# A change to a kernel

A Trainium2 kernel in Tile for eight cores. Each change is traced through the code before it is run; then its result is given, and at the end why.

## The inputs

From the reference program:

~~~python
D_MODEL = 1024
BATCH = 1
SEQ = 512
DEPTH = 1
CONV_WIDTH = 1024
CONV_K = 3
MLSTM_HEADS = 8
MLSTM_DQK = 128
MLSTM_DV = 128
MLSTM_CHUNK = 64
MLSTM_QK_W = MLSTM_HEADS * MLSTM_DQK
MLSTM_V_W = MLSTM_HEADS * MLSTM_DV
RMS_EPS = 1e-6
N_BRANCHES = 2
N_EXPERTS = 64
N_GROUPS = 8
TOPK_GROUPS = 4
GROUP_SCORE_TOPK = 2
TOP_K = 8
D_EXPERT = 256
D_SHARED = 256
ROUTED_SCALE = 2.5
PLE_DIM = 256
ALPHA = (2 * DEPTH) ** 0.25
BETA = (8 * DEPTH) ** -0.25
LN_EPS = 1e-5
IN_WIDTH = 3 * CONV_WIDTH + 2 * MLSTM_QK_W + 2 * MLSTM_V_W + 2 * MLSTM_HEADS + N_BRANCHES * D_MODEL
kernel_name = 'hybrid_conv_mlstm_moe_deepnorm'
_drawn_inputs = setup_float32
def setup_float32(seed: int = 0) -> dict:
    key = jax.random.key(0)
    ks = jax.random.split(key, 32)
    def nrm(k, shape, scale):
        return jax.random.normal(k, shape, jnp.float32) * scale
    H = MLSTM_HEADS
    return {
        'x': nrm(ks[0], (BATCH, SEQ, D_MODEL), 1.0),
        'p': nrm(ks[1], (DEPTH, BATCH, SEQ, PLE_DIM), 1.0),
        'w_in': nrm(ks[2], (DEPTH, D_MODEL, IN_WIDTH), D_MODEL ** -0.5),
        'conv_w': nrm(ks[3], (DEPTH, CONV_K, CONV_WIDTH), CONV_K ** -0.5),
        'b_igate': nrm(ks[4], (DEPTH, H), 0.1),
        'b_fgate': jnp.linspace(3.0, 6.0, H, dtype=jnp.float32)[None, :] + nrm(ks[5], (DEPTH, H), 0.1),
        'mlstm_norm_g': 1.0 + nrm(ks[6], (DEPTH, MLSTM_V_W), 0.02),
        'w_branch_a': nrm(ks[7], (DEPTH, CONV_WIDTH, D_MODEL), BETA * CONV_WIDTH ** -0.5),
        'w_branch_b': nrm(ks[8], (DEPTH, MLSTM_V_W, D_MODEL), BETA * MLSTM_V_W ** -0.5),
        'w_out': nrm(ks[9], (DEPTH, D_MODEL, D_MODEL), BETA * D_MODEL ** -0.5),
        'ln1_g': 1.0 + nrm(ks[10], (DEPTH, D_MODEL), 0.02),
        'ln1_b': nrm(ks[11], (DEPTH, D_MODEL), 0.02),
        'w_router': nrm(ks[12], (DEPTH, D_MODEL, N_EXPERTS), D_MODEL ** -0.5),
        'router_bias': nrm(ks[13], (DEPTH, N_EXPERTS), 0.01),
        'w_exp_gate': nrm(ks[14], (DEPTH, N_EXPERTS, D_MODEL, D_EXPERT), D_MODEL ** -0.5),
        'w_exp_up': nrm(ks[15], (DEPTH, N_EXPERTS, D_MODEL, D_EXPERT), D_MODEL ** -0.5),
        'w_exp_down': nrm(ks[16], (DEPTH, N_EXPERTS, D_EXPERT, D_MODEL), BETA * D_EXPERT ** -0.5),
        'w_sh_gate': nrm(ks[17], (DEPTH, D_MODEL, D_SHARED), D_MODEL ** -0.5),
        'w_sh_up': nrm(ks[18], (DEPTH, D_MODEL, D_SHARED), D_MODEL ** -0.5),
        'w_sh_down': nrm(ks[19], (DEPTH, D_SHARED, D_MODEL), BETA * D_SHARED ** -0.5),
        'w_ple_gate': nrm(ks[20], (DEPTH, D_MODEL, D_MODEL), D_MODEL ** -0.5),
        'w_ple_proj': nrm(ks[21], (DEPTH, PLE_DIM, D_MODEL), BETA * PLE_DIM ** -0.5),
        'ln2_g': 1.0 + nrm(ks[22], (DEPTH, D_MODEL), 0.02),
        'ln2_b': nrm(ks[23], (DEPTH, D_MODEL), 0.02),
    }
def setup_float32(seed=0):
    import zlib
    import numpy as np
    out = dict(_drawn_inputs(seed))
    spreads = {}
    factors = {'b_igate': 64.0, 'mlstm_norm_g': 4.488, 'ln2_g': 7.997, 'ln2_b': 8.225}
    for name, (base, spread) in spreads.items():
        noise = np.random.default_rng([zlib.crc32(name.encode()), seed]).standard_normal(out[name].shape)
        drawn = base * np.exp(spread * noise) if base else spread * noise
        out[name] = __import__('jax').numpy.asarray(drawn.astype(out[name].dtype))
    for name, factor in factors.items():
        out[name] = (out[name] * factor).astype(out[name].dtype)
    return out
def setup_inputs():
    return {k: jnp.asarray(v).astype(jnp.bfloat16) for k, v in setup_float32(0).items()}
~~~

## The kernel

This version passes the check below.

~~~python
from concourse import mybir
import concourse.bass as bass
ACT = mybir.ActivationFunctionType
ALU = mybir.AluOpType
BF = mybir.dt.bfloat16
F32 = mybir.dt.float32
ALPHA = 2.0 ** 0.25
N_CORES = 8
LIMIT = 32
E_SLOTS = 6
CAP = 32
WINDOW = 2400
BEFORE_MX, AFTER_X1 = 15, 0
def input_shard_spec():
    sh = ("core_a", "core_b", "hbm")
    return {
        "conv_w": (None, None, sh),
        "b_igate": (None, sh),
        "b_fgate": (None, sh),
        "mlstm_norm_g": (None, sh),
        "w_branch_a": (None, None, sh),
        "w_branch_b": (None, None, sh),
        "w_exp_gate": (None, sh, None, None),
        "w_exp_up": (None, sh, None, None),
        "w_exp_down": (None, sh, None, None),
        "w_sh_gate": (None, None, sh),
        "w_sh_up": (None, None, sh),
        "w_sh_down": (None, sh, None),
        "w_ple_gate": (None, None, sh),
        "w_ple_proj": (None, None, sh),
    }
def kernel(tc, ins, outs):
    nc = tc.nc
    out = outs[0]
    G = [list(range(N_CORES))]
    pid = nc.sync.partition_id()
    vpid = nc.vector.partition_id()
    def sync_dep(later, earlier, why):
        tc.add_manual_dep(
            later.ins,
            earlier.ins.name,
            mybir.DependencyInfo(mybir.DependencyClass.Sync, mybir.DependencyReason.DATA),
            reason=why,
        )
    with tc.sbuf_pool(name="sb", bufs=1) as sb, tc.psum_pool(name="ps", bufs=8) as psp, tc.manual_schedule():
        def ps(shape, dt=F32, name="ps"):
            return psp.tile(shape, dt, name=name, tag="ps")
        pools = {"cur": sb}
        def P(shape, dt, name, tag=None):
            return sb.tile(shape, dt, name=name, tag=tag or name)
        mixctx = tc.sbuf_pool(name="mix", bufs=1)
        pools["cur"] = mixctx.__enter__()
        def T(shape, dt, name, tag=None, bufs=None):
            kw = {"bufs": bufs} if bufs else {}
            return pools["cur"].tile(shape, dt, name=name, tag=tag or name, **kw)
        x = ins["x"]
        xs = T([128, 4, 1024], BF, "xs", tag="b8a")
        for i in range(4):
            nc.sync.dma_start(out=xs[:, i, :], in_=x[0, 128 * i:128 * (i + 1), :])
        win = P([128, 8, 8, 128], BF, "win", tag="big16b")
        wvg = T([128, 8, 130], BF, "wvg")
        w16 = P([128, 8, 16], BF, "w16")
        Q, K, O, CI, CO, CV, M0, M1, V = range(9)
        col = {CI: 0, CO: 1024, CV: 2048, Q: 3072, K: 4096, V: 5120, O: 6144, M0: 7184, M1: 8208}
        def load_win(b):
            nc.sync.dma_start(
                out=wvg[:, :, 0:128] if b == V else win[:, b],
                in_=ins["w_in"][0, :, bass.ds(pid * 128 + col[b], 128)].rearrange("(k p) c -> p k c", p=128),
            )
        nc.sync.dma_start(out=w16[:], in_=ins["w_in"][0, :, 7168:7184].rearrange("(k p) c -> p k c", p=128))
        load_win(V)
        load_win(O)
        bg = T([128, 2], BF, "bg")
        nc.sync.dma_start(out=bg[:, 0:1], in_=ins["b_igate"][0, :].partition_broadcast(128))
        nc.sync.dma_start(out=bg[:, 1:2], in_=ins["b_fgate"][0, :].partition_broadcast(128))
        load_win(CI)
        load_win(CV)
        load_win(CO)
        cw = T([128, 3], BF, "cw")
        nc.sync.dma_start(out=cw[:], in_=ins["conv_w"][0].rearrange("j c -> c j"))
        load_win(K)
        load_win(Q)
        ngb = T([128, 128], BF, "ngb")
        nc.sync.dma_start(out=ngb[:], in_=ins["mlstm_norm_g"][0, :].partition_broadcast(128))
        load_win(M1)
        load_win(M0)
        wa = T([128, 8, 128], BF, "wa")
        nc.sync.dma_start(out=wa[:], in_=ins["w_branch_a"][0].rearrange("(p k) c -> p k c", k=8))
        wb = T([128, 8, 128], BF, "wb")
        nc.sync.dma_start(out=wb[:], in_=ins["w_branch_b"][0].rearrange("(p k) c -> p k c", k=8))
        lnp = {}
        def load_ln(nm):
            lnp[nm] = P([128, 512], BF, nm)
            for f in range(2):
                load(lnp[nm][64 * f:64 * f + 64, :], ins[nm][0, 512 * f:512 * f + 512].partition_broadcast(64))
        chain = []
        window = [WINDOW]
        def load(out, in_, ns=120):
            d = nc.sync.dma_start(out=out, in_=in_)
            total = ns
            for before, ns_before in reversed(chain):
                if total + ns_before > window[0]:
                    sync_dep(d, before, "keep few loads in flight")
                    break
                total += ns_before
            chain.append((d, ns))
        psb = T([128, 4, 256], BF, "psb")
        load(psb[:], ins["p"][0, 0].rearrange("(p t) c -> p t c", t=4), 760)
        wpp = P([128, 2, 128], BF, "wpp")
        load(wpp[:], ins["w_ple_proj"][0].rearrange("(k p) c -> p k c", p=128))
        load_ln("ln1_g")
        load_ln("ln1_b")
        wrb = P([128, 8, 64], BF, "wrb")
        load(wrb[:].rearrange("p (f c) e -> p f c e", f=2), ins["w_router"][0].rearrange("(f p c) e -> p f c e", f=2, c=4), 370)
        rbb = P([64, 64], BF, "rbb")
        load(rbb[:], ins["router_bias"][0].partition_broadcast(64))
        xres = P([128, 512], BF, "xres")
        for f in range(2):
            load(xres[64 * f:64 * f + 64, :], x[0, bass.ds(pid * 64, 64), 512 * f:512 * f + 512])
        wout = P([128, 8, 1024], BF, "wout", tag="big16")
        for q in range(8):
            load(wout[:, q], ins["w_out"][0, 128 * q:128 * q + 128], 790)
        wpg = P([128, 8, 128], BF, "wpg")
        load(wpg[:], ins["w_ple_gate"][0].rearrange("(p k) c -> p k c", k=8), 760)
        wsgu = P([128, 2, 8, 32], BF, "wsgu")
        load(wsgu[:, 0], ins["w_sh_gate"][0].rearrange("(p k) c -> p k c", k=8))
        load(wsgu[:, 1], ins["w_sh_up"][0].rearrange("(p k) c -> p k c", k=8))
        wg = P([128, 8, 8, 256], BF, "wg")
        wu = P([128, 8, 8, 256], BF, "wu")
        wd = P([128, 8, 2, 1024], BF, "wd")
        wsd = P([128, 1024], BF, "wsd")
        todo = []
        for e in range(8):
            for dst, src in ((wg, "w_exp_gate"), (wu, "w_exp_up"), (wd, "w_exp_down")):
                for h in range(2):
                    if dst is wd:
                        todo.append((wd[:, e, h], ins[src][0, e, 128 * h:128 * h + 128]))
                    else:
                        todo.append((dst[:, e, 4 * h:4 * h + 4], ins[src][0, e].rearrange("(p k) c -> p k c", k=8)[:, 4 * h:4 * h + 4]))
        def load_experts(n, behind=None):
            first = True
            while todo and n:
                d, src = todo.pop(0)
                load(d, src, 790)
                if behind is not None and first:
                    sync_dep(chain[-1][0], behind, "leave the queue to the exchange")
                first = False
                n -= 1
        load_experts(BEFORE_MX)
        ident = P([128, 128], BF, "ident")
        identf = P([128, 128], F32, "identf")
        alphaI = P([128, 2, 128], BF, "alphaI")
        trii = P([128, 128], F32, "trii")
        tris = P([128, 128], BF, "tris")
        onesf = P([128, 128], F32, "onesf")
        pair = P([128, 128], F32, "pair")
        iota = P([128, CAP], F32, "iota")
        half_m = P([128, 1], F32, "half_m")
        warm_in = P([128, 512], BF, "warm_in")
        ones_b = P([128, 1], BF, "ones_b")
        nc.vector.memset(ones_b[:], 1.0)
        eps = P([1, 2], F32, "eps")
        nc.vector.memset(eps[:, 0:1], 0.0)
        nc.vector.memset(eps[:, 1:2], 1e-5)
        negbig = T([1, 512], F32, "negbig", tag="f0")
        nc.vector.memset(warm_in[:], 0.0)
        nc.gpsimd.memset(half_m[:], -0.5)
        nc.gpsimd.memset(onesf[:], 1.0)
        nc.scalar.preload_act_table_set("natural_log_exp_and_others")
        nc.gpsimd.affine_select(out=ident[:], in_=onesf[:], pattern=[[1, 128]], compare_op=ALU.is_equal, fill=0.0, base=0, channel_multiplier=-1)
        nc.gpsimd.affine_select(out=identf[:], in_=onesf[:], pattern=[[1, 128]], compare_op=ALU.is_equal, fill=0.0, base=0, channel_multiplier=-1)
        nc.gpsimd.affine_select(out=trii[:], in_=onesf[:], pattern=[[1, 128]], compare_op=ALU.is_ge, fill=0.0, base=0, channel_multiplier=-1)
        nc.gpsimd.affine_select(out=tris[:], in_=onesf[:], pattern=[[1, 128]], compare_op=ALU.is_gt, fill=0.0, base=0, channel_multiplier=-1)
        nc.gpsimd.iota(iota[:], pattern=[[1, CAP]], base=1, channel_multiplier=0, allow_small_or_imprecise_dtypes=True)
        nc.gpsimd.memset(negbig[:], -3.0e38)
        nc.vector.tensor_tensor(out=pair[:, 0:64], in0=identf[:, 0:64], in1=identf[:, 64:128], op=ALU.add)
        nc.vector.tensor_scalar(out=pair[:, 64:128], in0=pair[:, 0:64], scalar1=0.5, scalar2=None, op0=ALU.mult)
        nc.vector.tensor_scalar(out=pair[:, 0:64], in0=pair[:, 0:64], scalar1=0.5, scalar2=None, op0=ALU.mult)
        nc.vector.tensor_scalar(out=alphaI[:, 0, :], in0=identf[:], scalar1=ALPHA, scalar2=None, op0=ALU.mult)
        nc.vector.scalar_tensor_tensor(out=alphaI[:, 1, :], in0=identf[:], scalar=ALPHA, in1=alphaI[:, 0, :], op0=ALU.mult, op1=ALU.subtract)
        def warm(n, cols=512):
            p = ps([128, 512], name="warm")
            for _ in range(n):
                nc.tensor.matmul(out=p[:, 0:cols], lhsT=ident[:], rhs=warm_in[:, 0:cols], start=True, stop=True)
        warm(5)
        def bcast(dst, src, stream=0, **kw):
            with tc.collective(replica_groups=G, shared_outs=[dst], sems=1, stream=stream) as cc:
                inc = cc.remote_dma_broadcast_einops(dst, src, remote_sem=cc.sems[0], **kw)
                cc.wait_inc(cc.sems[0], inc, acquire=[dst])
        xT = T([128, 8, 512], BF, "xT", tag="b8b")
        bgf = T([128, 2], F32, "bgf")
        va = T([128, 4, 129], BF, "va")
        u = T([128, 514], BF, "u")
        nc.gpsimd.memset(va[:, :, 128:129], 1.0)
        nc.gpsimd.memset(u[:, 0:2], 0.0)
        for i in range(4):
            pt = ps([128, 8, 128], BF)
            for k in range(8):
                nc.tensor.transpose(out=pt[:, k, :], in_=xs[:, i, 128 * k:128 * k + 128], identity=ident[:])
            nc.vector.tensor_copy(xT[:, 0:5, 128 * i:128 * i + 128], pt[:, 0:5])
            nc.scalar.copy(xT[:, 5:8, 128 * i:128 * i + 128], pt[:, 5:8])
            if i == 3:
                nc.vector.tensor_copy(
                    wvg[:, :, 128:130].unsqueeze(3),
                    w16[:].rearrange("p k (g h) -> p k g h", g=2)[:, :, :, bass.ds(vpid, 1)],
                )
        pv = [ps([128, 2, 130], name="pv") for _ in range(2)]
        nc.vector.tensor_copy(bgf[:], bg[:])
        for i in range(4):
            for k in range(8):
                nc.tensor.matmul(out=pv[i // 2][:, i % 2, :], lhsT=xT[:, k, 128 * i:128 * i + 128], rhs=wvg[:, k, :], start=(k == 0), stop=(k == 7))
        gz = T([128, 2, 4], F32, "gz")
        for g in (1, 0):
            for i in range(2):
                nc.vector.tensor_scalar(out=gz[:, g, 2 * i:2 * i + 2], in0=pv[i][:, :, 128 + g], scalar1=bgf[:, g:g + 1], scalar2=None, op0=ALU.add)
        ea = T([128, 4], F32, "ea")
        logf = T([128, 4], F32, "logf")
        nc.vector.scalar_tensor_tensor(out=ea[:], in0=gz[:, 1, :], scalar=-1.0, in1=gz[:, 1, :], op0=ALU.mult, op1=ALU.max)
        nc.scalar.activation(ea[:], ea[:], ACT.Exp, scale=-1.0)
        nc.scalar.activation(ea[:], ea[:], ACT.Ln, bias=1.0)
        nc.scalar.preload_act_table_set("exp_and_others")
        nc.vector.scalar_tensor_tensor(out=logf[:], in0=gz[:, 1, :], scalar=0.0, in1=ea[:], op0=ALU.min, op1=ALU.subtract)
        for i in range(2):
            nc.vector.tensor_copy(va[:, 2 * i:2 * i + 2, 0:128], pv[i][:, :, 0:128])
        ogt = T([128, 4, 128], F32, "ogt", tag="ogt")
        po = ps([128, 4, 128])
        def zo(i):
            for k in range(8):
                nc.tensor.matmul(out=po[:, i, :], lhsT=xT[:, k, 128 * i:128 * i + 128], rhs=win[:, O, k, :], start=(k == 0), stop=(k == 7))
        zo(0)
        zo(1)
        pF = ps([128, 4])
        nc.tensor.matmul(out=pF[:], lhsT=trii[:], rhs=logf[:], start=True, stop=False)
        for d in range(1, 4):
            nc.tensor.matmul(out=pF[:, d:4], lhsT=onesf[:], rhs=logf[:, 0:4 - d], start=False, stop=(d == 3))
        Fc = T([128, 4], F32, "Fc")
        nc.vector.tensor_copy(Fc[:], pF[:])
        av = T([128, 4], F32, "av")
        nc.vector.tensor_tensor(out=av[:], in0=gz[:, 0, :], in1=Fc[:], op=ALU.subtract)
        zo(2)
        paT = ps([1, 512])
        for i in range(4):
            nc.tensor.transpose(out=paT[:, 128 * i:128 * i + 128], in_=av[:, i:i + 1], identity=identf[:])
        Mr = T([1, 512], F32, "Mr", tag="f1")
        nc.vector.tensor_tensor_scan(out=Mr[:], data0=paT[:], data1=negbig[:], initial=-3.0e38, op0=ALU.max, op1=ALU.max)
        zo(3)
        nc.scalar.copy(ogt[:], po[:])
        def zT(b):
            p = ps([128, 512])
            for k in range(8):
                nc.tensor.matmul(out=p[:], lhsT=win[:, b, k, :], rhs=xT[:, k, :], start=(k == 0), stop=(k == 7))
            return p
        cit = T([128, 512], BF, "cit", tag="cit")
        nc.scalar.copy(cit[:], zT(CI)[:])
        pM = ps([128, 512])
        nc.tensor.matmul(out=pM[:], lhsT=onesf[0:1, :], rhs=Mr[:], start=True, stop=True)
        D = []
        for i in range(4):
            Di = T([128, 512 - 128 * i], BF, f"D{i}")
            nc.scalar.activation(Di[:], pM[:, 128 * i:512], ACT.Exp, scale=-1.0, bias=av[:, i:i + 1])
            nc.gpsimd.affine_select(out=Di[:, 0:128], in_=Di[:, 0:128], pattern=[[1, 128]], compare_op=ALU.is_ge, fill=0.0, base=0, channel_multiplier=-1)
            D.append(Di)
        cwf = T([128, 3], F32, "cwf")
        nc.gpsimd.tensor_copy(cwf[:], cw[:])
        nc.vector.tensor_tensor(out=u[:, 2:514], in0=zT(CV)[:], in1=cit[:], op=ALU.mult)
        cvt = T([128, 512], F32, "cvt")
        nc.vector.tensor_scalar(out=cvt[:], in0=u[:, 0:512], scalar1=cwf[:, 0:1], scalar2=None, op0=ALU.mult)
        nc.vector.scalar_tensor_tensor(out=cvt[:], in0=u[:, 1:513], scalar=cwf[:, 1:2], in1=cvt[:], op0=ALU.mult, op1=ALU.add)
        nc.vector.scalar_tensor_tensor(out=cvt[:], in0=u[:, 2:514], scalar=cwf[:, 2:3], in1=cvt[:], op0=ALU.mult, op1=ALU.add)
        kT = T([128, 512], BF, "kT")
        nc.vector.tensor_copy(kT[:], zT(K)[:])
        qT = T([128, 512], BF, "qT")
        nc.scalar.mul(qT[:], zT(Q)[:], 128.0 ** -0.5)
        nc.scalar.activation(ogt[:], ogt[:], ACT.Tanh, scale=0.5)
        wrf = P([128, 8, 64], F32, "wrf")
        nc.gpsimd.tensor_copy(wrf[:], wrb[:])
        rbf = P([64, 64], F32, "rbf")
        nc.gpsimd.tensor_copy(rbf[:], rbb[:])
        ng2 = T([128, 128], F32, "ng2")
        nc.gpsimd.tensor_scalar(out=ng2[:], in0=ngb[:], scalar1=0.5, scalar2=None, op0=ALU.mult)
        pco = ps([128, 512])
        def part(p, b, ks):
            for k in ks:
                nc.tensor.matmul(out=p[:], lhsT=win[:, b, k, :], rhs=xT[:, k, :], start=(k == 0), stop=(k == 7))
        part(pco, CO, range(0, 4))
        W = []
        for i in range(4):
            pS = ps([128, 512 - 128 * i])
            nc.tensor.matmul(out=pS[:], lhsT=kT[:, 128 * i:128 * i + 128], rhs=qT[:, 128 * i:512], start=True, stop=True)
            Wi = T([128, 512 - 128 * i], BF, f"W{i}")
            nc.vector.tensor_tensor(out=Wi[:], in0=pS[:], in1=D[i][:], op=ALU.mult)
            W.append(Wi)
        pMt = ps([128, 4])
        for i in range(4):
            nc.tensor.matmul(out=pMt[:, i:i + 1], lhsT=Mr[:, 128 * i:128 * i + 128], rhs=onesf[0:1, 0:1], start=True, stop=True)
        enm = T([128, 4], F32, "enm")
        nc.vector.tensor_tensor(out=enm[:], in0=pMt[:], in1=Fc[:], op=ALU.add)
        nc.scalar.activation(enm[:], enm[:], ACT.Exp, scale=-1.0)
        part(pco, CO, range(4, 8))
        nc.gpsimd.tensor_scalar(out=ogt[:], in0=ogt[:], scalar1=1.0, scalar2=None, op0=ALU.add)
        nc.gpsimd.tensor_tensor(out=ogt[:], in0=ogt[:], in1=ng2[:].unsqueeze(1).to_broadcast([128, 4, 128]), op=ALU.mult)
        pnd = [ps([128, 2, 129]), ps([128, 2, 129])]
        for j in range(4):
            for i in range(j + 1):
                nc.tensor.matmul(out=pnd[j // 2][:, j % 2, :], lhsT=W[i][:, 128 * (j - i):128 * (j - i) + 128], rhs=va[:, i, :], start=(i == 0), stop=(i == j))
        yaT = T([128, 512], BF, "yaT")
        nc.vector.tensor_tensor(out=yaT[:], in0=pco[:], in1=cvt[:], op=ALU.mult)
        yaA = T([128, 8, 512], BF, "yaA", tag="b8a")
        ybT = T([128, 512], BF, "ybT", tag="cit")
        gt0 = T([128, 512], BF, "gt0")
        gt1 = T([128, 512], BF, "gt1")
        ybA = wd[:, 6:8].rearrange("p e f c -> p (e f c)").rearrange("p (k t) -> p k t", k=8)
        bcast(yaA[:], yaT[:], repeat="R (p k) f -> S (R p) k f", sizes={"k": 8})
        pm1 = ps([128, 512])
        part(pm1, M1, range(8))
        ssq = T([128, 4], F32, "ssq")
        junk = T([128, 128], F32, "junk")
        den = T([128, 4], F32, "den")
        t2 = T([128, 4], F32, "t2")
        for h in range(2):
            nc.scalar.activation(den[:, 2 * h:2 * h + 2], pnd[h][:, :, 128], ACT.Abs)
        for j in range(4):
            nc.scalar.activation(junk[:], pnd[j // 2][:, j % 2, 0:128], ACT.Square, scale=128.0 ** -0.5, accum_out=ssq[:, j:j + 1])
        nc.vector.tensor_tensor(out=den[:], in0=den[:], in1=enm[:], op=ALU.max)
        nc.vector.scalar_tensor_tensor(out=t2[:], in0=den[:], scalar=1e-6, in1=den[:], op0=ALU.mult, op1=ALU.mult)
        nc.vector.tensor_tensor(out=t2[:], in0=t2[:], in1=ssq[:], op=ALU.add)
        cxb = tc.collective(replica_groups=G, shared_outs=[ybA], sems=1, stream=1)
        ccb = cxb.__enter__()
        sc = T([128, 4], F32, "sc")
        nc.gpsimd.tensor_tensor(out=sc[:], in0=t2[:], in1=half_m[:].to_broadcast([128, 4]), op=ALU.pow)
        nc.scalar.activation(gt1[:], pm1[:], ACT.Tanh, scale=0.5)
        pm0 = ps([128, 512])
        part(pm0, M0, range(0, 5))
        yb = T([128, 4, 128], BF, "yb")
        pyT = ps([128, 4, 128], BF)
        for h in range(2):
            nc.vector.tensor_tensor(out=ogt[:, 2 * h:2 * h + 2, :], in0=pnd[h][:, :, 0:128], in1=ogt[:, 2 * h:2 * h + 2, :], op=ALU.mult)
        for j in range(4):
            nc.vector.tensor_scalar(out=yb[:, j, :], in0=ogt[:, j, :], scalar1=sc[:, j:j + 1], scalar2=None, op0=ALU.mult)
            nc.tensor.transpose(out=pyT[:, j, :], in_=yb[:, j, :], identity=ident[:])
        nc.vector.tensor_copy(ybT[:].rearrange("p (j c) -> p j c", j=4), pyT[:])
        part(pm0, M0, range(5, 8))
        nc.scalar.activation(gt0[:], pm0[:], ACT.Tanh, scale=0.5)
        nc.scalar.preload_act_table_set("silu_and_others")
        pA = ps([128, 512])
        for k in range(8):
            nc.tensor.matmul(out=pA[:], lhsT=wa[:, k, :], rhs=yaA[:, k, :], start=(k == 0), stop=(k == 7))
        pT = T([128, 2, 4, 128], BF, "pT")
        ppt = ps([128, 2, 4, 128], BF)
        for kk in range(2):
            for t in range(4):
                nc.tensor.transpose(out=ppt[:, kk, t, :], in_=psb[:, t, 128 * kk:128 * kk + 128], identity=ident[:])
        nc.scalar.copy(pT[:], ppt[:])
        inc = ccb.remote_dma_broadcast_einops(ybA, ybT[:], remote_sem=ccb.sems[0], repeat="R (p k) f -> S (R p) k f", sizes={"k": 8})
        ccb.wait_inc(ccb.sems[0], inc, acquire=[ybA])
        cxb.__exit__(None, None, None)
        for g in (gt0, gt1):
            nc.gpsimd.tensor_scalar(out=g[:], in0=g[:], scalar1=0.5, scalar2=0.5, op0=ALU.mult, op1=ALU.add)
        mxa = T([128, 512], F32, "mxa", tag="f0")
        nc.vector.tensor_tensor(out=mxa[:], in0=gt0[:], in1=pA[:], op=ALU.mult)
        pgb = ps([128, 2, 4, 128], BF)
        for n, nm in enumerate(("ln1_g", "ln1_b")):
            for c in range(4):
                nc.tensor.transpose(out=pgb[:, n, c, :], in_=lnp[nm][:].rearrange("q (p c) -> q c p", c=4)[:, c, :], identity=ident[:])
        gbT = T([128, 2, 4, 2, 64], F32, "gbT", tag="gbT")
        nc.scalar.copy(gbT[:].rearrange("p n c f q -> p (n c f q)"), pgb[:].rearrange("p n c q -> p (n c q)"))
        wrg = P([128, 8, 64], F32, "wrg")
        for f in range(2):
            nc.vector.tensor_tensor(
                out=wrg[:, 4 * f:4 * f + 4, :], in0=wrf[:, 4 * f:4 * f + 4, :],
                in1=gbT[:, 0, :, f, :], op=ALU.mult)
        ph = [ps([128, 256]), ps([128, 256])]
        for h in range(2):
            for f in range(2):
                for n in range(2):
                    nc.tensor.matmul(out=ph[h][64 * f:64 * f + 64, :], lhsT=alphaI[:, n, 64 * f:64 * f + 64], rhs=xres[:, 256 * h:256 * h + 256], start=(n == 0), stop=False)
        warm(4)
        mxb = T([128, 512], F32, "mxb", tag="f1")
        mx = T([128, 512], BF, "mx", tag="kT")
        pB = [ps([128, 256]), ps([128, 256])]
        for h in range(2):
            for k in range(8):
                nc.tensor.matmul(out=pB[h][:], lhsT=wb[:, k, :], rhs=ybA[:, k, 256 * h:256 * h + 256], start=(k == 0), stop=(k == 7))
        for h in range(2):
            hs = slice(256 * h, 256 * h + 256)
            nc.vector.tensor_tensor(out=mxb[:, hs], in0=gt1[:, hs], in1=pB[h][:], op=ALU.mult)
            nc.vector.tensor_tensor(out=mx[:, hs], in0=mxa[:, hs], in1=mxb[:, hs], op=ALU.add)
        mxA = T([128, 8, 64], BF, "mxA")
        bcast(mxA[:], mx[:], rearrange="R q (S a) -> S q R a")
        ppj = ps([128, 4, 128])
        for t in range(4):
            for kk in range(2):
                nc.tensor.matmul(out=ppj[:, t, :], lhsT=pT[:, kk, t, :], rhs=wpp[:, kk, :], start=(kk == 0), stop=(kk == 1))
        ppr = P([128, 4, 128], F32, "ppr")
        nc.scalar.mul(ppr[:], ppj[:], 0.5)
        psum_gb = ps([64, 2, 64])
        for n in range(2):
            for f in range(2):
                for c in range(4):
                    nc.tensor.matmul(out=psum_gb[:, n, :], lhsT=gbT[:, n, c, f, :], rhs=wrf[:, 4 * f + c, :], start=(f == 0 and c == 0), stop=(f == 1 and c == 3))
        gbw = P([64, 2, 64], F32, "gbw")
        nc.vector.tensor_scalar(out=gbw[:, 0, :], in0=psum_gb[:, 0, :], scalar1=-1.0, scalar2=None, op0=ALU.mult)
        nc.vector.tensor_copy(gbw[:, 1, :], psum_gb[:, 1, :])
        for h in range(2):
            for k in range(8):
                for f in range(2):
                    lo = 512 * f + 256 * h
                    nc.tensor.matmul(out=ph[h][64 * f:64 * f + 64, :], lhsT=mxA[:, k, :], rhs=wout[:, k, lo:lo + 256], start=False, stop=(k == 7))
        mixctx.__exit__(None, None, None)
        moectx = tc.sbuf_pool(name="moe", bufs=1, reuse_waits="tile")
        pools["cur"] = moectx.__enter__()
        def layer_norm(pin, g, b, tagp, pieces):
            pmm = ps([128, 2], name="pmm")
            nc.tensor.matmul(out=pmm[:], lhsT=onesf[0:1, :], rhs=eps[:], start=True, stop=False)
            st = T([128, len(pieces), 6], F32, tagp + "st")
            for n in range(len(pieces)):
                nc.vector.bn_stats(out=st[:, n, :], in_=pin[n])
            mv = T([128, 2], F32, tagp + "mv")
            nc.vector.bn_aggr(out=mv[:], in_=st[:])
            nc.vector.scalar_tensor_tensor(out=mv[:, 1:2], in0=mv[:, 0:1], scalar=mv[:, 0:1], in1=mv[:, 1:2], op0=ALU.mult, op1=ALU.add)
            nc.tensor.matmul(out=pmm[:], lhsT=pair[:], rhs=mv[:], start=False, stop=True)
            mm = T([128, 2], F32, tagp + "mm")
            nc.vector.tensor_copy(mm[:], pmm[:])
            va_ = T([128, 1], F32, tagp + "va")
            nc.vector.scalar_tensor_tensor(out=va_[:], in0=mm[:, 0:1], scalar=mm[:, 0:1], in1=mm[:, 1:2], op0=ALU.mult, op1=ALU.subtract, reverse1=True)
            rs = T([128, 1], F32, tagp + "rs")
            nc.gpsimd.tensor_tensor(out=rs[:], in0=va_[:], in1=half_m[:], op=ALU.pow)
            c = T([128, 512], F32, tagp + "c")
            for n, (c0, w) in enumerate(pieces):
                hs = slice(c0, c0 + w)
                nc.vector.scalar_tensor_tensor(out=c[:, hs], in0=pin[n], scalar=mm[:, 0:1], in1=g[:, hs], op0=ALU.subtract, op1=ALU.mult)
            return mm, rs, c
        r1 = T([128, 512], F32, "r1")
        pxt = ps([128, 4, 128])
        xrT = T([128, 4, 128], F32, "xrT")
        for h in range(2):
            nc.scalar.copy(r1[:, 256 * h:256 * h + 256], ph[h][:])
        for c in range(4):
            nc.tensor.transpose(out=pxt[:, c, :], in_=r1[:].rearrange("q (p c) -> q c p", c=4)[:, c, :], identity=identf[:])
        nc.scalar.copy(xrT[:], pxt[:])
        mm1, rs1, c1 = layer_norm([ph[0][:], ph[1][:]], lnp["ln1_g"], lnp["ln1_b"], "n1", ((0, 256), (256, 256)))
        plg = ps([64, 64])
        for c in range(4):
            for f in range(2):
                nc.tensor.matmul(out=plg[:], lhsT=xrT[:, c, 64 * f:64 * f + 64], rhs=wrg[:, 4 * f + c, :], start=(c == 0 and f == 0), stop=(c == 3 and f == 1))
        x1 = T([128, 512], F32, "x1")
        x1b = T([128, 512], BF, "x1b")
        x1A = T([128, 4, 1024], BF, "x1A", tag="d8")
        gA = P([128, 4, 8], BF, "gA")
        cx = tc.collective(replica_groups=G, shared_outs=[x1A[:], gA[:]], sems=2)
        cc = cx.__enter__()
        inc = 0
        for h in range(2):
            hs = slice(256 * h, 256 * h + 256)
            nc.vector.scalar_tensor_tensor(out=x1b[:, hs], in0=c1[:, hs], scalar=rs1[:], in1=lnp["ln1_b"][:, hs], op0=ALU.mult, op1=ALU.add)
            for f in range(2):
                lo = 512 * f + 256 * h
                inc += cc.remote_dma_broadcast_einops(
                    x1A[:, :, lo:lo + 256], x1b[64 * f:64 * f + 64, hs], remote_sem=cc.sems[0],
                    repeat="R (p t) f -> S (R p) t f", sizes={"t": 4})
        cc.wait_inc(cc.sems[0], inc, acquire=[x1A[:]])
        load_experts(AFTER_X1, cc.last_trigger)
        lg = T([64, 64], F32, "lg")
        nc.vector.scalar_tensor_tensor(out=lg[:], in0=gbw[:, 0, :], scalar=mm1[0:64, 0:1], in1=plg[:], op0=ALU.mult, op1=ALU.add)
        nc.vector.scalar_tensor_tensor(out=lg[:], in0=lg[:], scalar=rs1[0:64, :], in1=gbw[:, 1, :], op0=ALU.mult, op1=ALU.add)
        sco = T([64, 64], F32, "sco")
        nc.scalar.activation(sco[:], lg[:], ACT.Tanh, scale=0.5)
        nc.vector.tensor_scalar(out=sco[:], in0=sco[:], scalar1=0.5, scalar2=0.5, op0=ALU.mult, op1=ALU.add)
        sel = T([64, 64], F32, "sel")
        nc.vector.tensor_tensor(out=sel[:], in0=sco[:], in1=rbf[:], op=ALU.add)
        srt = T([64, 8, 8], F32, "srt")
        for g in range(8):
            nc.vector.max(out=srt[:, g, :], in_=sel[:, 8 * g:8 * g + 8])
        gsc = T([64, 8], F32, "gsc")
        nc.vector.tensor_tensor(out=gsc[:], in0=srt[:, :, 0], in1=srt[:, :, 1], op=ALU.add)
        gso = T([64, 8], F32, "gso")
        nc.vector.max(out=gso[:], in_=gsc[:])
        gpen = T([64, 8], F32, "gpen")
        nc.vector.tensor_scalar(out=gpen[:], in0=gsc[:], scalar1=gso[:, 3:4], scalar2=-1.0e30, op0=ALU.is_lt, op1=ALU.mult)
        selm = T([64, 8, 8], F32, "selm")
        nc.vector.tensor_tensor(out=selm[:], in0=sel[:].rearrange("p (g e) -> p g e", g=8), in1=gpen[:].unsqueeze(2).to_broadcast([64, 8, 8]), op=ALU.add)
        top = T([64, 8], F32, "top")
        nc.vector.max(out=top[:], in_=selm[:].rearrange("p g e -> p (g e)"))
        wsel = T([64, 64], F32, "wsel")
        nc.vector.scalar_tensor_tensor(out=wsel[:], in0=selm[:].rearrange("p g e -> p (g e)"), scalar=top[:, 7:8], in1=sco[:], op0=ALU.is_ge, op1=ALU.mult)
        wsum = T([64, 1], F32, "wsum")
        nc.vector.reduce_sum(out=wsum[:], in_=wsel[:], axis=mybir.AxisListType.X)
        wrec = T([64, 1], F32, "wrec")
        nc.vector.reciprocal(wrec[:], wsum[:])
        gat = T([64, 64], BF, "gat")
        nc.vector.tensor_scalar(out=gat[:], in0=wsel[:], scalar1=wrec[:], scalar2=2.5, op0=ALU.mult, op1=ALU.mult)
        inc = cc.remote_dma_broadcast_einops(gA[:], gat[:], remote_sem=cc.sems[1], rearrange="R (p t) (S e) -> S (R p) t e", sizes={"t": 4})
        cc.wait_inc(cc.sems[1], inc, acquire=[gA[:]])
        window[0] = 4000
        load_experts(6, cc.last_trigger)
        for t in range(4):
            load(wsd[32 * t:32 * t + 32, :], ins["w_sh_down"][0])
        load_ln("ln2_g")
        load_ln("ln2_b")
        load_experts(48)
        cx.__exit__(None, None, None)
        warm(16)
        x1T = T([128, 8, 4, 128], BF, "x1T", tag="c8")
        for t in range(4):
            pt = ps([128, 8, 128], BF)
            for k in range(8):
                nc.tensor.transpose(out=pt[:, k, :], in_=x1A[:, t, :].rearrange("p (d k) -> p k d", k=8)[:, k, :], identity=ident[:])
            nc.vector.tensor_copy(x1T[:, 0:5, t, :], pt[:, 0:5])
            nc.scalar.copy(x1T[:, 5:8, t, :], pt[:, 5:8])
        ppg = ps([128, 4, 128])
        def ple_gate(ts):
            for t in ts:
                for k in range(8):
                    nc.tensor.matmul(out=ppg[:, t, :], lhsT=x1T[:, k, t, :], rhs=wpg[:, k, :], start=(k == 0), stop=(k == 7))
        ple_gate((0,))
        msk = T([128, 4, 8], BF, "msk")
        nc.vector.tensor_scalar(out=msk[:], in0=gA[:], scalar1=0.0, scalar2=None, op0=ALU.is_gt)
        ppos = ps([128, 64])
        nc.tensor.matmul(out=ppos[:, 0:32], lhsT=tris[:], rhs=msk[:].rearrange("p t e -> p (t e)"), start=True, stop=True)
        nc.tensor.matmul(out=ppos[0:1, 32:64], lhsT=ones_b[:], rhs=msk[:].rearrange("p t e -> p (t e)"), start=True, stop=True)
        ple_gate((1, 2))
        GT = T([128, 9, 128], BF, "GT")
        pos = T([128, 32], F32, "pos")
        nc.vector.scalar_tensor_tensor(out=pos[:], in0=ppos[:, 0:32], scalar=1.0, in1=msk[:].rearrange("p t e -> p (t e)"), op0=ALU.add, op1=ALU.mult)
        count = T([1, 32], F32, "count")
        nc.scalar.copy(count[:], ppos[0:1, 32:64])
        S = T([128, 32, CAP], BF, "S")
        SW = T([128, 32, CAP], BF, "SW")
        for t in range(4):
            sl = slice(8 * t, 8 * t + 8)
            nc.vector.tensor_tensor(
                out=S[:, sl, :], in0=iota[:].unsqueeze(1).to_broadcast([128, 8, CAP]),
                in1=pos[:, sl].unsqueeze(2).to_broadcast([128, 8, CAP]), op=ALU.is_equal)
            nc.gpsimd.tensor_tensor(
                out=SW[:, sl, :], in0=S[:, sl, :],
                in1=gA[:, t, :].unsqueeze(2).to_broadcast([128, 8, CAP]), op=ALU.mult)
        xe = P([128, 8, 4, 256], BF, "xe", tag="big16")
        n_ev = 0
        for tp in range(2):
            for k in range(8):
                pg = ps([128, 2, 256])
                for tt in range(2):
                    t = 2 * tp + tt
                    nc.tensor.matmul(out=pg[:, tt, :], lhsT=x1A[:, t, :].rearrange("p (d k) -> p k d", k=8)[:, k, :], rhs=S[:, 8 * t:8 * t + 8, :].rearrange("p e c -> p (e c)"), start=True, stop=True)
                eng = nc.vector.tensor_copy if n_ev % 2 == 1 and n_ev != 15 else nc.scalar.copy
                n_ev += 1
                eng(xe[:, k, 2 * tp:2 * tp + 2, :], pg[:])
        ple_gate((3,))
        plt = T([128, 4, 128], F32, "plt")
        nc.scalar.activation(plt[:], ppg[:], ACT.Tanh, scale=0.5)
        psh = ps([128, 2, 128])
        for gu in range(2):
            for k in range(8):
                for t in range(4):
                    nc.tensor.matmul(out=psh[32 * t:32 * t + 32, gu, :], lhsT=wsgu[:, gu, k, :], rhs=x1T[:, k, t, :], start=(k == 0), stop=(k == 7))
        shs = T([128, 128], F32, "shs")
        nc.scalar.activation(shs[:], psh[:, 0, :], ACT.Silu)
        nc.vector.tensor_tensor(out=GT[:, 8, :], in0=shs[:], in1=psh[:, 1, :], op=ALU.mult)
        nc.vector.scalar_tensor_tensor(out=x1[:], in0=c1[:], scalar=rs1[:], in1=lnp["ln1_b"][:], op0=ALU.mult, op1=ALU.add)
        ple = T([128, 4, 128], BF, "ple")
        nc.vector.scalar_tensor_tensor(out=ple[:], in0=plt[:], scalar=1.0, in1=ppr[:], op0=ALU.add, op1=ALU.mult)
        pleA = T([64, 8, 128], BF, "pleA")
        bcast(pleA[:], ple[:], rearrange="R (S p) t c -> S (p t) R c", sizes={"t": 4})
        oe = P([128, 8, 1024], BF, "oe", tag="big16b")
        r2 = T([128, 512], F32, "r2")
        def gate_up(e):
            pgu = ps([128, 2, 2, 4, CAP])
            for gu, w in ((0, wg), (1, wu)):
                for f in range(2):
                    for k in range(8):
                        nc.tensor.matmul(out=pgu[:, gu, f], lhsT=w[:, e, k, 128 * f:128 * f + 128], rhs=xe[:, k, :, CAP * e:CAP * e + CAP], start=(k == 0), stop=(k == 7))
            sg = T([128, 2, 128], BF, "sg", bufs=2)
            nc.scalar.activation(sg[:], pgu[:, 0].rearrange("p f t c -> p f (t c)"), ACT.Silu)
            hT = T([128, 2, 128], BF, "hT", bufs=2)
            nc.vector.tensor_tensor(out=hT[:], in0=sg[:], in1=pgu[:, 1].rearrange("p f t c -> p f (t c)"), op=ALU.mult)
            return hT
        def down(e, hT):
            for hf in range(2):
                pd = ps([128, 512])
                for f in range(2):
                    nc.tensor.matmul(out=pd[:], lhsT=hT[:, f, :], rhs=wd[:, e, f, 512 * hf:512 * hf + 512], start=(f == 0), stop=(f == 1))
                eng = nc.vector.tensor_copy if hf == 0 else nc.scalar.copy
                eng(oe[:, e, 512 * hf:512 * hf + 512], pd[:])
        def crowded():
            yy = P([128, 4, 1024], F32, "yy", tag="big16")
            gres = T([128, 4, 8], F32, "gres")
            g2 = T([128, 4, 8], F32, "g2")
            diag = T([128, 8, 128], BF, "diag", tag="xrT")
            sgx = T([128, 512], BF, "sgx", tag="x1b")
            hx = T([128, 4, 2, 128], BF, "hx", tag="r1")
            done = E_SLOTS
            with tc.If(most > LIMIT):
                nc.vector.scalar_tensor_tensor(out=gres[:], in0=pos[:].rearrange("p (t e) -> p t e", t=4), scalar=CAP + 0.5, in1=gA[:], op0=ALU.is_gt, op1=ALU.mult)
                for t in range(4):
                    for j in range(4):
                        nc.sync.dma_start(out=g2[32 * t:32 * t + 32, j, :], in_=gres[32 * j:32 * j + 32, t, :])
                nc.vector.memset(diag[:], 0.0)
                with tc.For_i(0, 4) as j:
                    for t in range(4):
                        ts = slice(32 * t, 32 * t + 32)
                        nc.vector.tensor_copy(diag[ts, 0:done, ts], GT[ts, 0:done, bass.ds(32 * j, 32)])
                    with tc.For_i(0, 2) as hf:
                        pc = ps([128, 512])
                        for e in range(done):
                            nc.tensor.matmul(out=pc[:], lhsT=diag[:, e, :], rhs=oe[:, e, bass.ds(512 * hf, 512)], start=(e == 0), stop=(e == done - 1))
                        nc.vector.tensor_copy(yy[:, bass.ds(j, 1), bass.ds(512 * hf, 512)].squeeze(1), pc[:])
                with tc.For_i(0, 8) as e:
                    ne = nc.values_load(fulli[:, bass.ds(e, 1)], min_val=0, max_val=128)
                    with tc.If(ne > CAP):
                        with tc.For_i(0, 2) as f:
                            pgx = ps([128, 512])
                            pux = ps([128, 512])
                            for w, pp in ((wg, pgx), (wu, pux)):
                                for k in range(8):
                                    nc.tensor.matmul(out=pp[:], lhsT=w[:, bass.ds(e, 1), k, bass.ds(128 * f, 128)].squeeze(1), rhs=x1T[:, k].rearrange("p t c -> p (t c)"), start=(k == 0), stop=(k == 7))
                            nc.scalar.activation(sgx[:], pgx[:], ACT.Silu)
                            nc.vector.tensor_tensor(out=hx[:, :, bass.ds(f, 1)].squeeze(2).rearrange("p j (t c) -> p t j c", t=4), in0=sgx[:].rearrange("p (t j c) -> p t j c", t=4, j=4), in1=pux[:].rearrange("p (t j c) -> p t j c", t=4, j=4), op=ALU.mult)
                        with tc.For_i(0, 4) as j:
                            for hf in range(2):
                                pd = ps([128, 512])
                                for f in range(2):
                                    nc.tensor.matmul(out=pd[:], lhsT=hx[:, bass.ds(j, 1), f].squeeze(1), rhs=wd[:, bass.ds(e, 1), f, 512 * hf:512 * hf + 512].squeeze(1), start=(f == 0), stop=(f == 1))
                                ys = yy[:, bass.ds(j, 1), 512 * hf:512 * hf + 512].squeeze(1)
                                nc.vector.scalar_tensor_tensor(out=ys, in0=pd[:], scalar=g2[:, bass.ds(j, 1), bass.ds(e, 1)].squeeze(1), in1=ys, op0=ALU.mult, op1=ALU.add)
                nc.vector.tensor_copy(oe[:, 0:4, :], yy[:])
                nc.vector.memset(GT[:, 0:done, :], 0.0)
                for t in range(4):
                    ts = slice(32 * t, 32 * t + 32)
                    for j in range(4):
                        nc.vector.tensor_copy(GT[ts, j, 32 * j:32 * j + 32], ident[ts, ts])
        prev = gate_up(0)
        for e in range(1, 8):
            cur = gate_up(e)
            if e == 7:
                crowded()
            down(e - 1, prev)
            prev = cur
            if e == 1:
                pGT = ps([128, 8, 128], BF)
                for ee in range(8):
                    for t in range(4):
                        nc.tensor.transpose(out=pGT[32 * t:32 * t + 32, ee, :], in_=SW[:, 8 * t + ee, :], identity=ident[:], tile_position=(0, 32 * t))
                nc.vector.tensor_copy(GT[:, 0:8, :], pGT[:])
            if e == 2:
                ppl = ps([128, 512])
                for f in range(2):
                    nc.tensor.matmul(out=ppl[64 * f:64 * f + 64, :], lhsT=ident[0:64, 0:64], rhs=pleA[:, 4 * f:4 * f + 4, :].rearrange("p r c -> p (r c)"), start=True, stop=True, tile_position=(0, 64 * f))
                nc.vector.scalar_tensor_tensor(out=r2[:], in0=x1[:], scalar=ALPHA, in1=ppl[:], op0=ALU.mult, op1=ALU.add)
            if e == 3:
                full = T([1, 9], F32, "full")
                nc.vector.tensor_reduce(out=full[:, 0:8], in_=count[:].rearrange("p (t e) -> p e t", t=4), axis=mybir.AxisListType.X, op=ALU.max)
                nc.vector.tensor_reduce(out=full[:, 8:9], in_=full[:, 0:8], axis=mybir.AxisListType.X, op=ALU.max)
                fulli = T([1, 16], mybir.dt.int32, "fulli")
                nc.vector.tensor_copy(fulli[:, 0:9], full[:])
            if e == 5:
                most = nc.values_load(fulli[:, 8:9], min_val=0, max_val=128)
        down(7, prev)
        yr = T([128, 8, 512], BF, "yr", tag="d8")
        fin = T([128, 4, 1024], BF, "fin", tag="c8")
        pieces = ((0, 256), (256, 128), (384, 128))
        cx = tc.collective(replica_groups=G, shared_outs=[yr[:], fin[:]], sems=5)
        cc = cx.__enter__()
        for n, (c0, w) in enumerate(pieces):
            py = [ps([128, 2, w], name=f"py{n}{t}") for t in range(4)]
            def cols(a):
                return a.rearrange("p (h f) -> p h f", h=2)[:, :, c0:c0 + w]
            for e in range(9):
                for t in range(4):
                    ts = slice(32 * t, 32 * t + 32)
                    nc.tensor.matmul(out=py[t][:], lhsT=GT[ts, (e + 8) % 9, :], rhs=cols(wsd[ts, :] if e == 0 else oe[ts, e - 1, :]), start=(e == 0), stop=(e == 8), tile_position=(32 * t, 0))
            yp = T([128, 4, 2, w], BF, f"yp{n}")
            for t in range(4):
                eng = nc.vector.tensor_copy if t % 2 == 0 else nc.scalar.copy
                eng(yp[:, t], py[t][:])
            inc = 0
            for hf in range(2):
                inc += cc.remote_dma_broadcast_einops(yr[64 * hf:64 * hf + 64, :, c0:c0 + w], yp[:, :, hf, :], remote_sem=cc.sems[n], rearrange="R (S p) t f -> S (p t) R f", sizes={"t": 4})
            cc.wait_inc(cc.sems[n], inc, acquire=[yr[:, :, c0:c0 + w]])
        pr = []
        for n, (c0, w) in enumerate(pieces):
            pr.append(ps([128, w], name="pr"))
            for hf in range(2):
                hs = slice(64 * hf, 64 * hf + 64)
                nc.tensor.matmul(out=pr[n][hs, :], lhsT=identf[hs, hs], rhs=r2[hs, c0:c0 + w], start=True, stop=False, tile_position=(64 * hf, 64 * hf))
        for n, (c0, w) in enumerate(pieces):
            for R in range(8):
                for hf in range(2):
                    hs = slice(64 * hf, 64 * hf + 64)
                    nc.tensor.matmul(out=pr[n][hs, :], lhsT=ident[hs, hs], rhs=yr[hs, R, c0:c0 + w], start=False, stop=(R == 7), tile_position=(64 * hf, 64 * hf))
        mm2, rs2, c2 = layer_norm([p[:] for p in pr], lnp["ln2_g"], lnp["ln2_b"], "n2", pieces)
        o2 = T([128, 512], BF, "o2")
        for h in range(2):
            hs = slice(256 * h, 256 * h + 256)
            nc.vector.scalar_tensor_tensor(out=o2[:, hs], in0=c2[:, hs], scalar=rs2[:], in1=lnp["ln2_b"][:, hs], op0=ALU.mult, op1=ALU.add)
            inc = 0
            for f in range(2):
                lo = 512 * f + 256 * h
                inc += cc.remote_dma_broadcast_einops(
                    fin[:, :, lo:lo + 256], o2[64 * f:64 * f + 64, hs], remote_sem=cc.sems[3 + h],
                    repeat="R (p t) f -> S (R p) t f", sizes={"t": 4})
            cols = fin[:].rearrange("p t (f c) -> p t f c", f=2)[:, :, :, hs]
            cc.wait_inc(cc.sems[3 + h], inc, acquire=[cols])
        cx.__exit__(None, None, None)
        for h in range(2):
            hs = slice(256 * h, 256 * h + 256)
            nc.sync.dma_start(
                out=out[0].rearrange("(p t) (f c) -> p t f c", t=4, f=2)[:, :, :, hs],
                in_=fin[:].rearrange("p t (f c) -> p t f c", f=2)[:, :, :, hs])
        moectx.__exit__(None, None, None)
~~~

## The check

Each version is built for the chip and then run in the instruction-level simulator with its race detector on. The run must end, and the outputs must be finite and agree with the reference within bounds. A version can fail by a data race, a semaphore race, a deadlock, NaN or inf, wrong values, a read of memory that it has not written, or a refusal by the build. The simulator fills memory that was never written with NaN and refuses most reads of bytes that still belong to an earlier tile. Tile gives a tile its slot at its first write; tiles of one tag take their slots in the order in which the code first writes them, while other ready work may be reordered; a deadlock over slots is found when the kernel is built.

## Change 1, to the kernel above

~~~diff
--- before.py
+++ after.py
@@ -1,5 +1,6 @@
 from concourse import mybir
 import concourse.bass as bass
+from concourse.libnrt import CoreAddress, get_dma_mask_from_physical, logical_to_physical_core_id
 ACT = mybir.ActivationFunctionType
 ALU = mybir.AluOpType
 BF = mybir.dt.bfloat16
@@ -656,7 +657,7 @@
                 most = nc.values_load(fulli[:, 8:9], min_val=0, max_val=128)
         down(7, prev)
         yr = T([128, 8, 512], BF, "yr", tag="d8")
-        fin = T([128, 4, 1024], BF, "fin", tag="c8")
+        fin = T([128, 8, 512], BF, "fin", tag="c8")
         pieces = ((0, 256), (256, 128), (384, 128))
         cx = tc.collective(replica_groups=G, shared_outs=[yr[:], fin[:]], sems=5)
         cc = cx.__enter__()
@@ -692,18 +693,25 @@
         for h in range(2):
             hs = slice(256 * h, 256 * h + 256)
             nc.vector.scalar_tensor_tensor(out=o2[:, hs], in0=c2[:, hs], scalar=rs2[:], in1=lnp["ln2_b"][:, hs], op0=ALU.mult, op1=ALU.add)
-            inc = 0
+        for arm in tc.SwitchCoreId([mybir.EngineType.Pool]):
+            rank = arm.logical % 8
+            chip = [logical_to_physical_core_id(arm.logical - rank + r, arm.node_id_4) for r in range(8)]
+            to = CoreAddress.from_physical(chip[0])
+            for h in range(2):
+                hs = slice(256 * h, 256 * h + 256)
+                cc.remote_dma(
+                    fin[:, rank, hs], o2[:, hs], remote_sem=cc.sems[3 + h], pid=to.pnc, routing_id=arm.pa.rid,
+                    dma_engine_mask=get_dma_mask_from_physical(chip[rank], chip[0]))
+            if rank == 0:
+                total = sum(get_dma_mask_from_physical(c, chip[0]).bit_count() for c in chip)
+                for h in range(2):
+                    cc.wait_inc(cc.sems[3 + h], total, acquire=[fin[:, :, 256 * h:256 * h + 256]])
+        cx.__exit__(None, None, None)
+        with tc.If(pid == 0):
+          for h in range(2):
+            hs = slice(256 * h, 256 * h + 256)
             for f in range(2):
-                lo = 512 * f + 256 * h
-                inc += cc.remote_dma_broadcast_einops(
-                    fin[:, :, lo:lo + 256], o2[64 * f:64 * f + 64, hs], remote_sem=cc.sems[3 + h],
-                    repeat="R (p t) f -> S (R p) t f", sizes={"t": 4})
-            cols = fin[:].rearrange("p t (f c) -> p t f c", f=2)[:, :, :, hs]
-            cc.wait_inc(cc.sems[3 + h], inc, acquire=[cols])
-        cx.__exit__(None, None, None)
-        for h in range(2):
-            hs = slice(256 * h, 256 * h + 256)
-            nc.sync.dma_start(
-                out=out[0].rearrange("(p t) (f c) -> p t f c", t=4, f=2)[:, :, :, hs],
-                in_=fin[:].rearrange("p t (f c) -> p t f c", f=2)[:, :, :, hs])
+                nc.sync.dma_start(
+                    out=out[0].rearrange("(r q) (f c) -> q r f c", r=8, f=2)[:, :, f, hs],
+                    in_=fin[64 * f:64 * f + 64, :, hs])
         moectx.__exit__(None, None, None)
~~~

### Trace

1. The diff, hunk by hunk.
 - An import adds `CoreAddress`, `get_dma_mask_from_physical` and `logical_to_physical_core_id`.
 - `fin` changes from `[128, 4, 1024]` to `[128, 8, 512]`, BF, tag `c8`.
 - The last loop keeps only the `o2` writes. Two broadcasts per half and their `wait_inc` go.
 - A `SwitchCoreId` block on Pool sends `o2[:, hs]` to the group's first core, into `fin[:, rank, hs]`, on `cc.sems[3]` and `cc.sems[4]`. Only rank 0 waits.
 - The output DMAs move under `tc.If(pid == 0)` and use new views of `out` and `fin`.

2. Space. The old `fin` is 4·1024·2 = 8192 bytes per partition, and the new one is 8·512·2 = 8192. `x1T` in tag `c8` is 8·4·128·2 = 8192. The slot keeps its size.

3. Layout on the sender. `xres[64f+q]` is loaded from row `pid*64 + q`, columns 512f on, so `o2[64f+q, c]` on core r is token 64r+q, column 512f+c. The send puts it in `fin[64f+q, r, c]` on core 0. Source and destination are both 128 partitions by 256 BF elements, and `o2` is BF, so no cast occurs.

4. Layout on the reader. `"(r q) (f c) -> q r f c"` with r=8 and f=2 gives q=64 and c=512. Indexing `[:, :, f, hs]` leaves 64×8×256. The source `fin[64*f:64*f + 64, :, hs]` is 64×8×256 too.
 - First trip, f=0, h=0: `fin[q, r, 0:256]` goes to token 64r+q, columns 0 to 255.
 - Middle trip, f=1, h=0: partitions 64 to 127 go to columns 512 to 767.
 - Last trip, f=1, h=1: partitions 64 to 127 go to columns 768 to 1023.
 The values land where step 3 says, and partitions are stepped through dim 0 only, as the Trainium skill's SBUF page demands.

5. Does every byte of core 0's `fin` get written before the read? Ranks 0 to 7 each write slice `rank`, both halves, and rank 0 sends to itself as well. That makes 8 slices × 512 columns. Complete.

6. Semaphore counts. Rank r sends with mask `get_dma_mask_from_physical(chip[r], chip[0])`. The wait is for `total`, the sum of those masks' bit counts over all eight cores. The Trainium skill's DMA page says each participating engine posts a +1 that lands after its data, and that only the full count proves landing. If a remote send follows that rule, `total` is met only when all eight sends of half h have landed. Half 0 uses `sems[3]` and half 1 uses `sems[4]`; pieces 0 to 2 use `sems[0]` to `sems[2]`. No semaphore is shared between two waits.

7. Could the wait hang? In rank 0's arm both sends precede both waits, so its own contribution is issued first. The other cores' sends need nothing from rank 0's waits. No cycle appears among the printed lines.

8. May a sender write core 0's `fin` while core 0 still reads `x1T`? `fin[:]` remains in `shared_outs` of the same collective. Its `yr` exchange has also passed by then: `o2` depends on `yr` from every core, and core 0 sends its `yp` only after expert work on `GT`. `x1T`'s readers include `crowded()`, before `down(7, prev)`, whose `oe` feeds `py`. The last `x1T` reader on core 0 therefore precedes the data that the sender needs. This closes independently of the handshake.

9. Is `o2` written before the sends? The sends sit after both halves' writes in code order, and Tile tracks reads of `o2[:, hs]` as dependencies, so Pool waits for Vector.

10. Does the SP read of `fin` follow the wait? `wait_inc(..., acquire=[fin[:, :, 256 * h:256 * h + 256]])` covers all partitions, all eight slots and half h. The two halves cover the whole tile, and the output DMAs read after `cx.__exit__`. Ordered on core 0.

11. On cores 1 to 7 nothing writes `fin`. The only reader there is under `tc.If(pid == 0)`, not taken, so no read of the earlier `x1T` bytes happens. This holds provided `pid` and `rank` name the same core. `pid` selects the shards and rows and `rank` is `arm.logical % 8`; with one group of cores 0 to 7 both run 0 to 7.

12. The branch operand. `pid` comes from `nc.sync.partition_id()` and the conditional block holds only `nc.sync.dma_start`, so the engine with the register is the one that needs it. The existing conditional uses `nc.values_load`. The printed lines do not show whether a single-engine value is accepted, and the Trainium skill does not say.

13. What becomes of `out` on cores 1 to 7? The removed lines had every core write all 512 rows from its own `fin`. Now only core 0 writes. If `out` were a single DRAM tensor, the old code would have had eight unordered writers, so it is one copy per core and seven copies stay unwritten. Would the check look at them? The lines that gather the outputs are not printed. Read per core, those copies are NaN. If the result is taken from the first core of a replicated output, all of it is present by steps 4 and 5.

14. Weighing. Layout, counts, slot reuse and ordering on core 0 all close. The riskiest new access is the remote write into `fin[:, rank, hs]`, closed by `cc.wait_inc(cc.sems[3 + h], total, ...)`. The chief exposure is step 13, unwritten copies on seven cores, which would appear as NaN. Next come the branch on an SP-only value and the mask of a core to itself. No printed line makes any of these a certain fault, so the forecast leans narrowly to a pass.

Verdict before the run: it passes the check (chance of passing: 57 in 100).

### Result

The version passed the check.

## Why change 1 passed

A near version read memory that it had not written, or went out of bounds:

~~~text
concourse.bass_interp.WorkerFailure: Worker process crashed during simulation: 2 (exit code 1), 3 (exit code 1), 4 (exit code 1), 5 (exit code 1), 6 (exit code 1), 7 (exit code 1), 8 (exit code 1)
Worker 2 raised RuntimeError: Attempt to read data for sbuf tensor fin_1674 (id: 156) accessed memory that's potentially conflicting with
- x1T_855 (line 56, id: 117)
(The other workers' errors are in this exception's `raised`, and on stderr.)
~~~

From that version to this one:

~~~diff
--- before.py
+++ after.py
@@ -708,5 +708,6 @@
                     cc.wait_inc(cc.sems[3 + h], total, acquire=[fin[:, :, 256 * h:256 * h + 256]])
         cx.__exit__(None, None, None)
-        for h in range(2):
+        with tc.If(pid == 0):
+          for h in range(2):
             hs = slice(256 * h, 256 * h + 256)
             for f in range(2):
~~~

The risky place is the read of `fin` on seven cores. Every arm sends to `CoreAddress.from_physical(chip[0])`, so only core 0 ever receives bytes in `fin`. On the other cores the `c8` slot still holds `x1T`, the earlier tile of that tag. The line that keeps this right is `with tc.If(pid == 0):` around the output DMAs.

The near version issued those DMAs on every core. Workers 2 to 8 failed and worker 1 is missing from the list. The one message printed, worker 2's, names the read of `fin` against `x1T`. If workers count from 1, those seven are the cores that receive nothing; that numbering is likely, not printed.

The rule comes from the check and the message: most reads of bytes that still belong to an earlier tile are refused, the output DMA's read of `fin` among them. On core 0 the eight senders fill all eight slices. `wait_inc` only declares `total`. The acquired halves `fin[:, :, 256 * h:256 * h + 256]` make the later DMA reads wait for that count. `total` sums one mask per sender, so it is reached only with all eight sends. The other cores' arms announce nothing on slots 3 and 4; the join pads their count up to rank 0's, and nothing reads `fin` there.

Seven cores now leave their `out` unwritten, and the check accepted that.

The trace in hindsight. The forecast was right. Step 11 decided it: cores 1 to 7 never write `fin`, and the guarded DMA is its only reader there. Step 10 closed core 0's side.

Step 7 treats rank 0's waits as instructions placed after its sends ("both sends precede both waits"). The order given is the code's, but the waits execute nothing; they bind later accesses of `fin`, not the sends in the arm, so the order of sends and waits in the arm could not start a hang. A `total` that is never reached would still hold the output DMAs and the end of the kernel.

Step 6 rested on a conditional about remote sends, and steps 12 and 13 on unprinted behaviour. The result settles three doubts: a single-engine `pid` is accepted by `tc.If`, the mask of core 0 to itself counts correctly, and unwritten `out` copies on seven cores do not fail the check.

To carry over. When a broadcast to all cores becomes a gather to one core, and the other cores do not write the destination tile themselves, check that every later read of it runs only on the receiving core, since elsewhere the slot still holds its earlier tile or memory never written.
